# A change to a kernel

A Trainium2 kernel in raw Bass. Each change is traced through the code before it is run; then its result is given, and at the end why.

## The inputs

From the reference program:

~~~python
D_MODEL = 1024
BATCH = 1
SEQ = 512
DEPTH = 1
CHUNK = 64
CONV_W = D_MODEL
CONV_A_K = 3
LRU_W = D_MODEL
LRU_HEADS = 8
LRU_BW = LRU_W // LRU_HEADS
CONV_B_K = 4
LRU_C = 8.0
D_FF = 4 * D_MODEL
N_MOD = 6
N_IN = 3 * CONV_W + 2 * LRU_W + 2 * D_MODEL
EPS = 1e-6
SPLITS = (CONV_W, 2 * CONV_W, 3 * CONV_W, 3 * CONV_W + LRU_W,
          3 * CONV_W + 2 * LRU_W, 3 * CONV_W + 2 * LRU_W + D_MODEL)
kernel_name = "hybrid_shortconv_rglru_sandwich_adaln"
_drawn_inputs = setup_inputs
def setup_inputs(seed: int = 0) -> dict:
    key = jax.random.key(seed)
    ks = jax.random.split(key, 24)
    L, D = DEPTH, D_MODEL
    f32 = jnp.float32
    def nrm(k, shape, scale):
        return jax.random.normal(k, shape, f32) * scale
    u = jax.random.uniform(ks[15], (L, LRU_W), f32, 0.9, 0.999)
    return {
        "x": nrm(ks[0], (BATCH, SEQ, D), 1.0),
        "c": nrm(ks[1], (BATCH, D), 1.0),
        "w_mod": nrm(ks[2], (L, D, N_MOD * D), 0.5 * D ** -0.5),
        "b_mod": nrm(ks[3], (L, N_MOD * D), 0.02),
        "g_pre_mix": 1.0 + nrm(ks[4], (L, D), 0.02),
        "g_post_mix": 1.0 + nrm(ks[5], (L, D), 0.02),
        "w_in": nrm(ks[6], (L, D, N_IN), D ** -0.5),
        "conv_a_w": nrm(ks[7], (L, CONV_A_K, CONV_W), CONV_A_K ** -0.5),
        "conv_a_b": nrm(ks[8], (L, CONV_W), 0.02),
        "w_a_out": nrm(ks[9], (L, CONV_W, D), CONV_W ** -0.5),
        "conv_b_w": nrm(ks[10], (L, CONV_B_K, LRU_W), CONV_B_K ** -0.5),
        "conv_b_b": nrm(ks[11], (L, LRU_W), 0.02),
        "w_gate_r": nrm(ks[12], (L, LRU_HEADS, LRU_BW, LRU_BW), LRU_BW ** -0.5),
        "b_gate_r": nrm(ks[13], (L, LRU_W), 0.02),
        "w_gate_i": nrm(ks[14], (L, LRU_HEADS, LRU_BW, LRU_BW), LRU_BW ** -0.5),
        "b_gate_i": nrm(ks[16], (L, LRU_W), 0.02),
        "lru_lambda": jnp.log(u) - jnp.log1p(-u),
        "w_b_out": nrm(ks[17], (L, LRU_W, D), LRU_W ** -0.5),
        "w_o": nrm(ks[18], (L, D, D), D ** -0.5),
        "g_pre_mlp": 1.0 + nrm(ks[19], (L, D), 0.02),
        "g_post_mlp": 1.0 + nrm(ks[20], (L, D), 0.02),
        "w_mlp_up": nrm(ks[21], (L, D, D_FF), D ** -0.5),
        "w_mlp_down": nrm(ks[22], (L, D_FF, D), D_FF ** -0.5),
    }
def setup_inputs(seed=0):
    import zlib
    import numpy as np
    out = dict(_drawn_inputs(seed))
    spreads = {}
    factors = {'g_pre_mix': 5.911,
     'g_post_mix': 8.0,
     'conv_a_b': 64.0,
     'conv_b_b': 64.0,
     'b_gate_r': 200.0,
     'b_gate_i': 200.0,
     'g_pre_mlp': 28.139,
     'g_post_mlp': 104.964}
    for name, (base, spread) in spreads.items():
        noise = np.random.default_rng([zlib.crc32(name.encode()), seed]).standard_normal(out[name].shape)
        drawn = base * np.exp(spread * noise) if base else spread * noise
        out[name] = __import__('jax').numpy.asarray(drawn.astype(out[name].dtype))
    for name, factor in factors.items():
        out[name] = (out[name] * factor).astype(out[name].dtype)
    return out
~~~

## The kernel

This version passes the check below. Parts that the changes do not touch are left out, as marked.

~~~python
import concourse.bass as bass
from concourse import mybir
from contextlib import ExitStack
def hybrid_layer_kernel(nc, x, c, w_mod, b_mod, g_pre_mix, g_post_mix, w_in, conv_a_w, conv_a_b,
                        w_a_out, conv_b_w, conv_b_b, w_gate_r, b_gate_r, w_gate_i, b_gate_i,
                        lru_lambda, w_b_out, w_o, g_pre_mlp, g_post_mlp, w_mlp_up, w_mlp_down, out):
    f32 = mybir.dt.float32
    f32r = mybir.dt.float32r
    ALU = mybir.AluOpType
    ACT = mybir.ActivationFunctionType
    AX = mybir.AxisListType
    ds = bass.ds
    P = 128
    SEQ, D = x.shape[1], x.shape[2]
    NB = D // P
    TB = SEQ // P
    FB = w_mlp_up.shape[2] // P
    HALF = D // 2
# ... lines 19 to 30 left out
    PRODUCTS, SPLITS = 7, 4
    KHALF = FB // 2
    GROUP = 4
    DGROUPS = KHALF // GROUP
    CHUNKS = 2 * DGROUPS
# ... lines 36 to 42 left out
    w_sums = nc.dram_tensor("w_dn_sums", (4, CHUNKS, P, 2, HALF), f32, kind="Internal").ap()
    x_v = x[0].rearrange("(t p) d -> p t d", p=P)
    out_v = out[0].rearrange("(t p) d -> p t d", p=P)
    COL_B, COL_C, COL_V, COL_XB, COL_G, COL_UA, COL_UB = [j * D for j in range(7)]
    ctx = ExitStack()
    with ctx:
        def sem(name):
            return ctx.enter_context(nc.semaphore(name))
# ... lines 51 to 62 left out
        stat = sb("stat", [P, 16])
        eps_t = sb("eps_t", [P, 1])
        ysum = sb("ysum", [P, 3 * TB])
        zsum = sb("zsum", [P, 3 * TB])
        KIB = 1024
# ... lines 68 to 73 left out
        O_XS, O_HT, O_YA, O_YB, O_RING, O_RAW, O_HM, O_MB, O_MR, O_GS = [
# ... lines 75 to 77 left out
        xs = at("xs", [P, TB, D], O_XS)
# ... lines 79 to 81 left out
        wo2_hi = at("wo2_hi", [P, RING, D], O_HT, f32r)
        wo2_lo = at("wo2_lo", [P, RING, D], O_HT + 16 * KIB, f32r)
# ... lines 84 to 92 left out
        w_hi = at("w_hi", [P, RING, D], O_RING, f32r)
        w_lo = at("w_lo", [P, RING, D], O_RING + 16 * KIB, f32r)
        raw = at("raw", [P, RING, D], O_RAW)
        xnt = at("xnt", [P, NB, SEQ], O_HM)
        hm = at("hm", [P, NB, SEQ], O_HM)
        modb = at("modb", [P, 4 * D], O_MB)
        modb_lo = at("modb_lo", [P, 4 * D], O_MB, f32r)
        modb_hi = at("modb_hi", [P, HALF], O_XS + (NB - 1) * ROW, f32r)
        modb_hi_last = at("modb_hi_last", [P, HALF], O_HT, f32r)
        modraw = at("modraw", [P, 2, 2, HALF], O_MR)
        g_bc = at("g_bc", [P, 2, D], O_MR)
        gel = at("gel", [P, SEQ], O_GS)
        sig_a = at("sig_a", [P, SEQ], O_GS + ROW)
        picked = at("picked", [P, HALF // P, P], O_GS)[:, :, :]
        M0_BUFS = 14
        mod0_raw = [at(f"mod0_raw{b}", [P, 2, 2 * P], off) for b, off in
                    enumerate([O_YB + 2 * KIB * b for b in range(12)] + [O_MR + 2 * KIB * b for b in range(2)])]
        mod0 = at("mod0", [P, 2, D], O_YB + 24 * KIB)
# ... lines 111 to 117 left out
        xc, xc_hi, xc_lo, c_sb, ca, r_t, i_t, t_t, a_t, q_t = [
            at(nm, [P, SEQ], O_YB + ROW * k, f32r if nm in ("xc_hi", "xc_lo") else f32)
            for k, nm in enumerate("xc xc_hi xc_lo c_sb ca r_t i_t t_t a_t q_t".split())]
# ... lines 121 to 125 left out
        y1 = at("y1", [P, D], O_HM)
        xn2 = at("xn2", [P, D], O_HM + 4 * KIB)
        junk = at("junk", [P, D], O_HM + 12 * KIB)
        junk0 = at("junk0", [P, D], O_GS)
# ... lines 130 to 132 left out
        tx_hi = [at(f"tx_hi{i}", [P, NB // 2, TOK], off, f32r)
                 for i, off in enumerate((O_HM, O_HM + 4 * KIB, O_MB, O_MB + 8 * KIB))]
        tx_lo = [at(f"tx_lo{i}", [P, NB // 2, TOK], off, f32r)
                 for i, off in enumerate((O_HM + 8 * KIB, O_HM + 12 * KIB, O_MB + 4 * KIB, O_MR))]
        wop_hi = at("wop_hi", [P, PRODUCTS, QUAD], O_RING, f32r)
        wop_lo = at("wop_lo", [P, PRODUCTS, QUAD], O_RING + 16 * KIB, f32r)
# ... lines 139 to 152 left out
        hd_hi = at("hd_hi", [P, 2, GROUP, TOK], O_HM, f32r)
        hd_lo = at("hd_lo", [P, 2, GROUP, TOK], O_HM + 8 * KIB, f32r)
        raw_y = at("raw_y", [P, CHUNKS, D], O_YB)
        d_p1 = at("d_p1", [P, 2, HALF], O_MB)
        d_u2 = at("d_u2", [P, 2, HALF], O_MB + 4 * KIB)
        d_p5 = at("d_p5", [P, 2, HALF], O_MB + 8 * KIB)
        y2 = at("y2", [P, 2, D], O_MR)
        junk2 = at("junk2", [P, D], O_GS)
        ps = ctx.enter_context(nc.psum_tensor("ps", [P, 8, HALF], f32))
        B_R, B_I, B_T0, B_T1 = 4, 5, 6, 7
        C_GX, C_BS, C_BC, NEARLY = 0, NB, 2 * NB, 3 * NB
        C_GM, C_AB, C_BB, C_BR, C_BI, C_LAM, C_AW = [NEARLY + i * NB for i in range(7)]
        C_BW = C_AW + KA * NB
        NCOL = C_BW + KB * NB
        early = [(C_GX, g_pre_mix[0].rearrange("(b p) -> b p", p=P)),
                 (C_BS, b_mod[0, 0:2 * D].rearrange("(b p) -> b p", p=P))]
# ... lines 169 to 242 left out
        unit_done = sem("unit_done")
# ... lines 244 to 283 left out
        gm_ready = sem("gm_ready")
# ... lines 285 to 289 left out
        y_sq = sem("y_sq")
        y_sqrt = sem("y_sqrt")
        y_gained = sem("y_gained")
        y_rstd = sem("y_rstd")
# ... lines 294 to 313 left out
        prod_done = sem("prod_done")
# ... lines 315 to 323 left out
        d_copied = sem("d_copied")
        d_summed = sem("d_summed")
        hd_hi_ready = sem("hd_hi_ready")
        hd_lo_ready = sem("hd_lo_ready")
        z_out = sem("z_out")
# ... lines 329 to 338 left out
        def wo_count(k):
            return split_count(U_WO) + WO_ORDER.index(k)
# ... lines 341 to 359 left out
        def wait(eng, semaphore, count):
            if not isinstance(count, int) or count > 0:
                eng.wait_ge(semaphore, count)
        def mm3(dst, l_hi, l_lo, r_hi, r_lo, first, last, chained=False):
            nc.tensor.matmul(dst, l_hi, r_hi, start=first, stop=False, skip_group_check=chained)
            nc.tensor.matmul(dst, l_hi, r_lo, start=False, stop=False, skip_group_check=chained)
            return nc.tensor.matmul(dst, l_lo, r_hi, start=False, stop=last, skip_group_check=chained)
        OP_A11, OP_A12, OP_S2, OP_S1, OP_S3, OP_S4, OP_A22 = range(PRODUCTS)
        AFTER_P1, AFTER_P2, AFTER_P6, AFTER_P5, AFTER_P7, AFTER_P3, AFTER_P4 = range(1, PRODUCTS + 1)
        R1 = (4, 7)
# ... lines 370 to 378 stand in the diff
        down_raw = [raw[:, j, :] for j in range(RING)] + [raw_y[:, j, :] for j in RAW_Y]
        down_raw_in = raw_in + rows_in[0:CHUNKS]
        def rows_before(b):
            return 16 * len(range(b, NB * len(GROUPS), M0_BUFS))
        def chunk_count(i):
            turn, slot = divmod(i, RAW_SLOTS)
            return 16 * turn + (raw_count(U_DOWN) if slot < RING else rows_before(slot - RING) + 16)
        def w_dn_part(upper, right, c):
            k = KHALF * upper + 2 * c
            return w_dn_v[:, k:k + 2, right * HALF:(right + 1) * HALF]
        DOWN_PART = {D_A11: (0, 0), D_A12: (1, 0), D_A22: (1, 1)}
        def chunk_rows(i):
            p, c = divmod(i, CHUNKS)
            return w_sums[SUMS.index(p), c] if p in SUMS else w_dn_part(*DOWN_PART[p], c)
        def lane_count(l, n, step):
            return 16 * (2 * n - 1 + step + (l == 0))
        def sum_pieces():
            first = {D_S1: (0, 1), D_S3: (0, 0)}
            added = {D_S1: (1, 1), D_S2: (0, 0), D_S4: (1, 0), D_S3: (0, 1)}
            before = {D_S2: D_S1, D_S4: D_S2}
            for p in SUMS:
                for c in range(CHUNKS):
                    start = w_dn_part(*first[p], c) if p in first else w_sums[SUMS.index(before[p]), c]
                    yield w_sums[SUMS.index(p), c], start, w_dn_part(*added[p], c)
        def hid_part(upper, late, g):
            k = KHALF * upper + GROUP * g
            return hid[:, k:k + GROUP, late * TOK:(late + 1) * TOK]
        HD_PART = {D_A11: (0, 0), D_A12: (1, 0), D_S1: (0, 0), D_S2: (0, 0), D_S3: (0, 1), D_A22: (0, 0), D_S4: (1, 1)}
        HSUM_ORDER = (D_S1, D_S3, D_S2, D_A22)
        def wait_down(eng, p, tb):
            if tb == 0:
                eng.wait_ge(prod_done, PRODUCTS * NPAIR + p + 1)
            else:
                eng.wait_ge(unit_done, U_DOWN + CHUNKS * (p + 1))
        def hsum_count(p, g):
            return 4 + DGROUPS * HSUM_ORDER.index(p) + g + 1
        def copied_count(p, tb):
            return 2 * (D_A11, D_S1, D_S2).index(p) + tb + 1
        def summed_count(p, tb):
            return 2 * (D_S3, D_A12, D_S4).index(p) + tb + 1
        SUMMED_WITH = {D_S3: D_S1, D_A12: D_A11, D_S4: D_S2}
# ... lines 420 to 427 left out
        def load_vectors(eng, some, rows, base, semaphore):
            for off, vec in some:
                eng.dma_start(rows[off - base:off - base + vec.shape[0], :], vec).then_inc(semaphore, 16)
        block = ctx.enter_context(nc.Block())
        @block.sync
        def _(sp_eng):
            def load_unit(u, slot, src):
                wait(sp_eng, w_lo_ready, split_count(u - RING))
                sp_eng.sem_inc(loads_begun, 1)
                dst = raw[:, slot, :]
                if len(src.shape) == 3:
                    dst = dst.rearrange("p (k n) -> p k n", k=NB)
                sp_eng.dma_start(dst, src).then_inc(raw_in[slot], 16)
            def load_gates(n):
                wait(sp_eng, g_lo_ready, n)
                sp_eng.dma_start(graw[:, 0, :], w_gate_r[0, ds(n, 1)].rearrange("a p j -> p (a j)")).then_inc(graw_in, 16)
                sp_eng.dma_start(graw[:, 1, :], w_gate_i[0, ds(n, 1)].rearrange("a p j -> p (a j)")).then_inc(graw_in, 16)
            def load_mod0(g, m):
                r = NB * g + m
                if r >= M0_BUFS:
                    g0, m0 = divmod(r - M0_BUFS, NB)
                    if g0 == 0 and m0 < PE_ROWS:
                        sp_eng.wait_ge(mod0_rows, m0 + 1)
                    else:
                        sp_eng.wait_ge(mod0_acc, acc_count(g0, m0))
                k0 = GROUPS[g][0]
                src = w_mod_v[:, m, 0:2 * D].rearrange("p (a n) -> p a n", a=2)
                sp_eng.dma_start(mod0_raw[r % M0_BUFS][:, :, :], src[:, :, k0 * P:(k0 + 2) * P]).then_inc(rows_in[r % M0_BUFS], 16)
            def load_first_units(k):
                src = w_in_v[:, k, COL_C:COL_C + 3 * D].rearrange("p (j n) -> p j n", j=3)
                sp_eng.dma_start(raw0[:, k, :].rearrange("p (j n) -> p j n", j=3),
                                 src[:, :, 0:2 * P]).then_inc(raw0_in[k], 16)
            for t in range(TB):
                sp_eng.dma_start(xs[:, t, :], x_v[:, t, :]).then_inc(xr_in[t], 16)
# ... lines 462 to 464 left out
            load_vectors(sp_eng, vectors, vrows, NEARLY, vec_in)
# ... lines 466 to 473 left out
            sp_eng.dma_start(raw0b[:, :, :], w_in_v[:, :, COL_B:COL_B + 2 * P]).then_inc(raw0b_in, 16)
            def load_mix(n):
                for j, col in enumerate((COL_XB, COL_C, COL_V, COL_B)):
# ... lines 477 to 480 left out
            sp_eng.wait_ge(mod0_acc, acc_count(len(GROUPS) - 1, NB - 1))
            load_gates(0)
            load_gates(1)
            with sp_eng.Fori(3, NB) as n:
# ... lines 485 to 488 left out
            for j, (view, col) in enumerate(gate_cols):
                load_unit(U_GATE + j, j, view[:, :, ds(col, P)])
            def mod_and_next(n, nxt, nxt_cols):
                for j, (view, col) in enumerate(nxt_cols):
                    wait(sp_eng, mod_acc, 8 * n + 2 * j - 2)
                    sp_eng.sem_inc(loads_begun, 1)
                    sp_eng.dma_start(modraw[:, j % 2, :, :],
                                     w_mod_v[:, 2 * j:2 * j + 2, ds(2 * D + n * HALF, HALF)]).then_inc(modraw_in[j % 2], 16)
                    load_unit(U_GATE + 4 * n + 4 + j, j, view[:, :, ds(col + nxt * P, P)])
            mod_and_next(0, 1, gate_cols)
            with sp_eng.Fori(1, NB - 1) as n:
# ... lines 500 to 503 left out
            sp_eng.wait_ge(mod_acc, 8 * NB)
            sp_eng.dma_start(g_bc[:, 0, :], g_post_mix[0:1, :].to_broadcast([P, D])).then_inc(gbc_in, 16)
            sp_eng.dma_start(g_bc[:, 1, :], g_post_mlp[0:1, :].to_broadcast([P, D])).then_inc(gbc_in, 16)
            for k in range(NB):
                if k >= RING:
                    sp_eng.wait_ge(w_lo_ready, wo_count(k - RING))
                load_unit(U_WO + k, k % RING, w_o_v[:, k, :])
            sp_eng.wait_ge(m_f32, NB)
            for t in range(TB):
                sp_eng.dma_start(xs[:, t, :], x_v[:, t, :]).then_inc(xr_in[t], 16)
            for j in range(NCONV):
                load_unit(U_UP + j, j, w_up_v[:, :, j * P:(j + 1) * P])
            def load_pair(n, b):
                if isinstance(n, int) and n < 2:
                    sp_eng.wait_ge(w_lo_ready, split_count(U_UP + 2 * b + 1))
                else:
                    sp_eng.wait_ge(wop_lo_ready, SPLITS * (n - 1))
                sp_eng.sem_inc(loads_begun, 1)
                lower, upper = slice(0, NB // 2), slice(NB // 2, NB)
                f1, f2 = NCONV * P + 2 * n * P, NCONV * P + 2 * n * P + P
                for i, (ks, col) in enumerate(((lower, f2), (upper, f2), (lower, f1), (upper, f1))):
                    sp_eng.dma_start(up_raw[:, b, i, :].rearrange("p (k n) -> p k n", k=NB // 2),
# ... lines 526 to 528 left out
            with sp_eng.Fori(1, NPAIR // 2) as q:
                load_pair(2 * q, 0)
                load_pair(2 * q + 1, 1)
            def load_chunk(i):
                if i >= RAW_SLOTS:
                    sp_eng.wait_ge(w_lo_ready, split_count(U_DOWN + i - RAW_SLOTS))
                slot = i % RAW_SLOTS
                sp_eng.dma_start(down_raw[slot].rearrange("p (k n) -> p k n", k=2), chunk_rows(i)).then_inc(down_raw_in[slot], 16)
            for j in range(RING):
                sp_eng.wait_ge(wop_lo_ready, SPLITS * (NPAIR - 1 + j // 2))
                sp_eng.sem_inc(loads_begun, 1)
                load_chunk(j)
            load_chunk(RING)
            load_chunk(RING + 1)
            for j, product in enumerate((AFTER_P1, AFTER_P2, AFTER_P3)):
                sp_eng.wait_ge(prod_done, PRODUCTS * (NPAIR - 1) + product)
                load_chunk(RING + 2 + 2 * j)
                load_chunk(RING + 3 + 2 * j)
            for i in range(RAW_SLOTS, CHUNKS * PRODUCTS):
                p, c = divmod(i, CHUNKS)
                if p in SUMS and c == 0:
# ... lines 550 to 558 stand in the diff
        @block.gpsimd
        def _(pool):
            nc.gpsimd.memset(ident[:, :], 0.0).then_inc(const_ready, 1)
            pool.wait_ge(const_ready, 1)
            nc.gpsimd.affine_select(out=ident[:, :], in_=ident[:, :], compare_op=ALU.not_equal, fill=1.0,
                                    base=0, pattern=[[-1, P]], channel_multiplier=1).then_inc(const_ready, 1)
            nc.gpsimd.memset(ones[:, :], 1.0).then_inc(const_ready, 1)
            nc.gpsimd.memset(eps_t[:, :], EPS).then_inc(const_ready, 1)
            def first_units_lo(k):
                pool.wait_ge(w0_hi_ready, k + 1)
# ... lines 569 to 586 left out
            for i in range(4):
                pool.wait_ge(unit_done, 4 * NB // 2 + 4 * i)
                nc.gpsimd.memset(modb[:, i * D:(i + 1) * D], 0.0).then_inc(zeromb_ready, 1)
            pool.wait_ge(zeromb_ready, 4)
            pool.dma_start(modb[0:1, :], b_mod[0:1, 2 * D:6 * D]).then_inc(pool_in0, 16)
# ... lines 592 to 602 left out
        def _(act):
            A = nc.scalar.activation
            def split_hi(u, slot, u_free=None):
                if u_free is None:
                    u_free = 0 if isinstance(u, int) and u < N_FIRST + RING else u - RING + 1
                wait(act, unit_done, u_free)
# ... lines 609 to 613 left out
            A(ysum[:, 3 * TB - 1:3 * TB], eps_t[:, 0:1], ACT.Sigmoid)
            act.wait_ge(c_sum, 1)
            A(c_act[:, :], ps[:, B_T0, 0:NB], ACT.Sigmoid).then_inc(sig_c, 1)
            A(ysum[:, 3 * TB - 2:3 * TB - 1], eps_t[:, 0:1], ACT.Sqrt)
            for t in range(TB):
                act.wait_ge(xr_in[t], 16)
                wait(act, x_sq, t)
                A(junk0[:, :], xs[:, t, :], ACT.Square, accum_out=stat[:, t:t + 1]).then_inc(x_sq, 1)
                act.wait_ge(x_sq, t + 1)
                A(stat[:, 4 + t:5 + t], stat[:, t:t + 1], ACT.Sqrt, scale=1.0 / D, bias=eps_t[:, 0:1]).then_inc(x_sqrt, 1)
# ... lines 624 to 628 left out
            def modulate(k, g):
                act.wait_ge(col0_ready, col0_count(g))
                A(xnt[:, k, :], ps[:, k, :] if g == 0 else xnt[:, k, :], ACT.Identity, scale=s_mix[:, k:k + 1],
                  bias=mcol[:, k:k + 1]).then_inc(h_f32, 1)
# ... lines 633 to 662 left out
            def recurrence(n):
                act.wait_ge(gates_done, n + 1)
                bank_r, bank_i = gate_banks(n)
                A(r_t[:, :], ps[:, bank_r, :], ACT.Sigmoid, bias=cols[:, ds(C_BR + n, 1)]).then_inc(r_ready, 1)
                A(i_t[:, :], ps[:, bank_i, :], ACT.Sigmoid, bias=cols[:, ds(C_BI + n, 1)]).then_inc(i_ready, 1)
                act.wait_ge(r_ready, n + 1)
                A(t_t[:, :], r_t[:, :], ACT.Tanh, scale=k_pos[:, ds(n, 1)]).then_inc(t_ready, 1)
                A(a_t[:, :], r_t[:, :], ACT.Exp, scale=k_neg[:, ds(n, 1)]).then_inc(a_ready, 1)
                act.wait_ge(a_ready, n + 1)
                A(q_t[:, :], a_t[:, :], ACT.Square).then_inc(q_ready, 1)
            def recurrence_root(n):
                act.wait_ge(q2_ready, n + 1)
                A(q_t[:, :], q_t[:, :], ACT.Sqrt).then_inc(mult_ready, 1)
            def mix(n, after_xb, splits):
                xb_bank = bank(n, 0)
                act.wait_ge(unit_done, done(n, 0))
# ... lines 679 to 681 left out
                A(xc[:, :], ps[:, xb_bank, :], ACT.Identity, scale=cols[:, ds(C_BW + (KB - 1) * NB + n, 1)],
                  bias=cols[:, ds(C_BB + n, 1)]).then_inc(xc_tap, 1)
                first = isinstance(n, int)
                if first:
                    act.wait_ge(unit_done, done(n, 1))
# ... lines 687 to 695 left out
                if not first:
                    act.wait_ge(unit_done, 4 * n + 2)
# ... lines 698 to 703 left out
                A(ca[:, :], cvp[:, KA - 1:], ACT.Identity, scale=cols[:, ds(C_AW + (KA - 1) * NB + n, 1)],
                  bias=cols[:, ds(C_AB + n, 1)]).then_inc(ca_tap, 1)
# ... lines 706 to 721 left out
            def mod_hi(n, hi):
                A(hi[:, :], modb[:, ds(n * HALF, HALF)], ACT.Copy).then_inc(mod_hi_ready, 1)
            def mod_columns(n):
                A(modb[:, ds(n * HALF, HALF)], ps[:, B_T0, :], ACT.Copy).then_inc(mod_copied, 1)
            def gate(n):
                later = not isinstance(n, int)
                act.wait_ge(unit_done, U_GATE + 4 * n + 1)
# ... lines 729 to 735 left out
                act.wait_ge(unit_done, U_GATE + 4 * n + 2)
# ... lines 737 to 742 left out
                act.wait_ge(unit_done, U_GATE + 4 * n + 4)
# ... lines 744 to 758 left out
            def w_o_hi(k):
                j = k % RING
                if k >= RING:
                    act.wait_ge(unit_done, U_BOUT + k + 1)
# ... lines 763 to 774 left out
            def y_squares(t):
                if t < TB - 1:
                    act.wait_ge(y_done, t + 1)
                else:
                    act.wait_ge(unit_done, U_UP)
                for h in range(2):
                    A(junk[:, h * HALF:(h + 1) * HALF], ps[:, 2 * (t % 2) + h, :], ACT.Square,
                      accum_out=ysum[:, 2 * t + h:2 * t + h + 1]).then_inc(y_sq, 1)
                    if h == 0:
                        act.wait_ge(y_sq, 3 * t + 1)
                        A(ysum[:, 2 * TB + t:2 * TB + t + 1], ysum[:, 2 * t:2 * t + 1], ACT.Identity, scale=1.0 / D,
                          bias=eps_t[:, 0:1]).then_inc(y_sq, 1)
                act.wait_ge(y_sq, 3 * t + 3)
                A(stat[:, 12:13], ysum[:, 2 * t + 1:2 * t + 2], ACT.Sqrt, scale=1.0 / D,
                  bias=ysum[:, 2 * TB + t:2 * TB + t + 1]).then_inc(y_sqrt, 1)
            def up_split_hi(j):
                split_hi(U_UP + j, j, U_WO + j + 1)
            for t in range(TB):
# ... lines 793 to 798 left out
                A(junk[:, :], xs[:, t, :], ACT.Square, accum_out=stat[:, t:t + 1]).then_inc(x1_sq, 1)
                act.wait_ge(x1_sq, t + 1)
                A(stat[:, 13:14], stat[:, t:t + 1], ACT.Sqrt, scale=1.0 / D, bias=eps_t[:, 0:1]).then_inc(x1_sqrt, 1)
# ... lines 802 to 806 left out
                if t == 2:
                    act.wait_ge(gm_ready, 2)
                act.wait_ge(xn2_tr, t + 1)
                for k in range(NB // 2):
                    A(h2f[t // 2][:, k, t % 2 * P:(t % 2 + 1) * P], ps[:, B_R + 2 * (t % 2), k * P:(k + 1) * P], ACT.Identity,
                      scale=s_mlp[:, k:k + 1], bias=mcol[:, NB + k:NB + k + 1]).then_inc(h2_f32, 1)
                for part, semaphore in enumerate((h2_f32, h2_f32_dve)):
                    act.wait_ge(semaphore, NB // 2 * (t + 1))
# ... lines 815 to 817 left out
            def conv_hidden(j):
                act.wait_ge(unit_done, U_UP + j + 1)
# ... lines 820 to 822 left out
                A(hid[:, j, :], relu_t[:, j % 2, :], ACT.Square).then_inc(hid_ready, 1)
            def tx_split_hi(i, count):
                act.wait_ge(tx_f32, count)
# ... lines 826 to 837 left out
            def hidden_f1(n):
# ... lines 839 to 841 left out
                A(hid[:, ds(NCONV + 2 * n, 1), :], cf[:, 0:1, :], ACT.Square).then_inc(hid_ready, 1)
            def hidden_hi(a):
                p, g = divmod(a, DGROUPS)
                if a == 0:
                    act.wait_ge(prod_done, PRODUCTS * (NPAIR - 1) + AFTER_P6)
                elif a == 1:
                    act.wait_ge(prod_done, PRODUCTS * (NPAIR - 1) + AFTER_P5)
                else:
                    act.wait_ge(unit_done, U_DOWN + 2 * a - 2)
# ... lines 851 to 853 left out
                else:
                    act.wait_ge(hid_ready, KHALF * upper + GROUP * (g + 1))
                A(hd_hi[:, a % 2, :, :], hid_part(upper, late, g), ACT.Copy).then_inc(hd_hi_ready, 1)
            def down_hi(i):
                if i < RING:
                    act.wait_ge(prod_done, PRODUCTS * (NPAIR - 1) + (AFTER_P2, AFTER_P5, AFTER_P3, AFTER_P4)[i])
                else:
                    act.wait_ge(unit_done, U_DOWN + i - RING + 1)
                act.wait_ge(down_raw_in[i % RAW_SLOTS], chunk_count(i))
                A(w_hi[:, i % RING, :], down_raw[i % RAW_SLOTS], ACT.Copy).then_inc(w_hi_ready, 1)
            def down_copy(dst, p, tb):
                wait_down(act, p, tb)
                A(dst[:, tb, :], ps[:, D_BANK[p] + tb, :], ACT.Copy).then_inc(d_copied, 1)
            def hidden_f2_relu(n, b):
                act.wait_ge(prod_done, PRODUCTS * n + AFTER_P4)
                wait(act, hid_ready, NCONV + 2 * n)
                A(cf[:, 1, 0:TOK], ps[:, R1[b], 0:TOK], ACT.Relu, scale=-1.0).then_inc(cf2_relu, 1)
                act.wait_ge(c22_ready, n + 1)
                A(cf[:, 1, TOK:SEQ], c22_sb[:, :], ACT.Relu, scale=-1.0).then_inc(cf2_relu, 1)
            def hidden_f2(n):
                act.wait_ge(cf2_relu, 2 * n + 2)
                A(hid[:, ds(NCONV + 2 * n + 1, 1), :], cf[:, 1:2, :], ACT.Square).then_inc(hid_ready, 1)
            def pair(n, b, more):
                first = isinstance(n, int) and n == 0
                wait(act, prod_done, PRODUCTS * n)
                if first:
                    act.wait_ge(unit_done, U_UP + NCONV)
# ... lines 881 to 883 left out
                act.wait_ge(prod_done, PRODUCTS * n + AFTER_P1)
# ... lines 885 to 888 left out
                if more:
                    act.wait_ge(prod_done, PRODUCTS * n + AFTER_P2)
                    op_hi_a1(n + 1, 1 - b)
                act.wait_ge(prod_done, PRODUCTS * n + AFTER_P6)
# ... lines 893 to 896 left out
                act.wait_ge(prod_done, PRODUCTS * n + AFTER_P5)
# ... lines 898 to 906 left out
                if more:
                    act.wait_ge(prod_done, PRODUCTS * n + AFTER_P3)
# ... lines 909 to 916 left out
            conv_hidden(1)
            op_hi_s21(0)
            tx_split_hi(TX3, 2)
            conv_hidden(2)
            tx_split_hi(TX4, 4)
            op_hi_s34(0)
            conv_hidden(3)
            over_pairs(act, pair)
            down_hi(2)
            hidden_f2_relu(NPAIR - 1, 1)
# ... lines 927 to 932 stand in the diff
                if a == DGROUPS * D_S3:
                    down_copy(d_u2, D_S2, 0)
                down_hi(2 * a + 1)
                if a == DGROUPS * D_S3:
                    down_copy(d_u2, D_S2, 1)
                if a == DGROUPS * D_A12 + 2:
                    for tb in range(2):
                        down_copy(d_p1, D_A11, tb)
                    act.wait_ge(gm_ready, 2)
                    A(modb[:, 3 * D + HALF:4 * D], modb[:, 3 * D + HALF:4 * D], ACT.Identity, scale=-1.0).then_inc(gm_ready, 1)
# ... lines 943 to 972 stand in the diff
            def f(t):
                return t.bitcast(f32)
            def split_lo(u, slot):
                dve.wait_ge(w_hi_ready, split_count(u))
                V.tensor_tensor(w_lo[:, slot, :], raw[:, slot, :], f(w_hi[:, slot, :]), ALU.subtract).then_inc(w_lo_ready, 1)
            dve.wait_ge(sig_c, 1)
            V.tensor_tensor(c_act[:, :], c_act[:, :], ps[:, B_T0, 0:NB], ALU.mult).then_inc(cact, 1)
            dve.wait_ge(cact, 1)
            def softplus_step(i):
                if i == 0:
# ... lines 983 to 988 left out
                elif i == 2:
                    ins = V.tensor_tensor(sp[:, 2, :], sp[:, 1, :], sp[:, 3, :], ALU.mult)
                elif i == 3:
                    ins = V.tensor_tensor(sp[:, 3, :], sp[:, 2, :], sp[:, 2, :], ALU.mult)
                elif i == 4:
                    ins = V.tensor_scalar(sp[:, 4, :], sp[:, 3, :], 1.0 / 17, None, ALU.mult)
                elif 5 <= i < 12:
                    ins = V.scalar_tensor_tensor(sp[:, 4, :], sp[:, 4, :], 1.0 / (25 - 2 * i), sp[:, 3, :], ALU.add, ALU.mult)
                elif i == 12:
                    ins = V.scalar_tensor_tensor(sp[:, 4, :], sp[:, 4, :], 1.0, sp[:, 2, :], ALU.add, ALU.mult)
                elif i == 13:
                    ins = V.tensor_scalar(sp[:, 5, :], cols[:, C_LAM:C_LAM + NB], -LRU_C, 0.0, ALU.mult, ALU.max)
                elif i == 14:
                    ins = V.scalar_tensor_tensor(k_pos[:, :], sp[:, 4, :], 2.0 * LRU_C, sp[:, 5, :], ALU.mult, ALU.add)
                elif i == 15:
# ... lines 1004 to 1030 left out
            for t in range(TB):
                dve.wait_ge(x_sqrt, t + 1)
                V.reciprocal(stat[:, 8 + t:9 + t], stat[:, 4 + t:5 + t]).then_inc(x_rstd, 1)
                dve.wait_ge(x_rstd, t + 1)
                V.tensor_scalar(xs[:, t, :], xs[:, t, :], stat[:, 8 + t:9 + t], None, ALU.mult).then_inc(x_norm, 1)
# ... lines 1036 to 1059 left out
            def diagonal_product(src, count):
                wait(dve, diag_step, 2 * count)
                V.tensor_tensor(picked, src.rearrange("p (b j) -> p b j", j=P),
                                ident[:, None, :].to_broadcast([P, HALF // P, P]), ALU.mult).then_inc(diag_step, 1)
            def diagonal_sum(dst, count):
                dve.wait_ge(diag_step, 2 * count + 1)
# ... lines 1066 to 1077 left out
            def mix(n, after_conv, splits):
                first = isinstance(n, int)
                if first:
                    dve.wait_ge(unit_done, done(n, 2))
# ... lines 1082 to 1095 left out
                if not first:
                    dve.wait_ge(unit_done, 4 * n + 3)
# ... lines 1098 to 1111 left out
                dve.wait_ge(unit_done, done(n, 3))
# ... lines 1113 to 1128 left out
            def mod_lo(n, hi):
                dve.wait_ge(mod_hi_ready, n + 1)
                V.tensor_tensor(modb_lo[:, ds(n * HALF, HALF)], modb[:, ds(n * HALF, HALF)], f(hi[:, :]),
                                ALU.subtract).then_inc(mod_lo_ready, 1)
            def gate(n, after_g):
                def mod_chunk(j):
                    dve.wait_ge(modraw_in[j % 2], 16 * (2 * n + j // 2 + 1))
                    for a in range(2):
                        wait(dve, mod_acc, 8 * n + 2 * j + a)
                        V.scalar_tensor_tensor(modb[:, ds(n * HALF, HALF)], modraw[:, j % 2, a, :],
                                               c_act[:, 2 * j + a:2 * j + a + 1], modb[:, ds(n * HALF, HALF)],
# ... lines 1140 to 1151 left out
                dve.wait_ge(unit_done, U_GATE + 4 * n + 3)
# ... lines 1153 to 1166 left out
            for n in range(NB):
                dve.wait_ge(unit_done, U_BOUT + n + 1)
                dve.wait_ge(sigb_ready, n + 1)
                V.tensor_tensor(sig_b[:, n, :], sig_b[:, n, :], ps[:, n % RING, :], ALU.mult).then_inc(bout_scaled, 1)
                if n < RING:
                    dve.wait_ge(mod_copied, 6)
                    diagonal_product(modb[:, D + n * HALF:D + (n + 1) * HALF], n)
# ... lines 1174 to 1179 left out
                elif n == RING:
                    dve.wait_ge(gbc_in, 32)
                    dve.wait_ge(mod_copied, 8)
                    V.tensor_tensor(modb[:, 0:D], modb[:, 0:D], g_bc[:, 0, :], ALU.mult).then_inc(gm_ready, 1)
# ... lines 1184 to 1203 left out
            dve.wait_ge(gm_ready, 1)
            V.tensor_tensor(modb[:, 3 * D:4 * D], modb[:, 3 * D:4 * D], g_bc[:, 1, :], ALU.mult).then_inc(gm_ready, 1)
            dve.wait_ge(m_lo_ready, NB)
            for t in range(TB):
                for h in range(2):
                    dve.wait_ge(y_sq, 3 * t + 2 * h + 1)
                    V.tensor_tensor(y1[:, h * HALF:(h + 1) * HALF], ps[:, 2 * (t % 2) + h, :],
                                    modb[:, h * HALF:(h + 1) * HALF], ALU.mult).then_inc(y_gained, 1)
                dve.wait_ge(y_sqrt, t + 1)
                V.reciprocal(stat[:, 14:15], stat[:, 12:13]).then_inc(y_rstd, 1)
                dve.wait_ge(y_rstd, t + 1)
                dve.wait_ge(y_gained, 2 * t + 2)
                dve.wait_ge(xr_in[t], 32)
                V.scalar_tensor_tensor(xs[:, t, :], y1[:, :], stat[:, 14:15], xs[:, t, :], ALU.mult, ALU.add).then_inc(x1_ready, 1)
# ... lines 1218 to 1222 left out
                V.reciprocal(stat[:, 15:16], stat[:, 13:14]).then_inc(x1_rstd, 1)
                dve.wait_ge(x1_rstd, t + 1)
                wait(dve, xn2_tr, t)
                V.tensor_scalar(xn2[:, :], xs[:, t, :], stat[:, 15:16], None, ALU.mult).then_inc(xn2_ready, 1)
# ... lines 1227 to 1246 left out
            def tx_split_lo(i, count):
                dve.wait_ge(tx_hi_ready, count)
# ... lines 1249 to 1266 left out
            def pair(n, b, more):
# ... lines 1268 to 1275 left out
                dve.wait_ge(prod_done, PRODUCTS * n + AFTER_P2)
# ... lines 1277 to 1283 left out
                dve.wait_ge(prod_done, PRODUCTS * n + AFTER_P7)
# ... lines 1285 to 1289 left out
                else:
                    split_lo_down(0)
                    hidden_lo(0)
                dve.wait_ge(prod_done, PRODUCTS * n + AFTER_P3)
                dve.wait_ge(u2_copied, n + 1)
                V.tensor_tensor(cf[:, 0, TOK:SEQ], u2_sb[:, :], ps[:, R2[b], 0:TOK], ALU.add).then_inc(c12_ready, 1)
            def split_lo_down(i):
                dve.wait_ge(w_hi_ready, split_count(U_DOWN + i))
                V.tensor_tensor(w_lo[:, i % RING, :], down_raw[i % RAW_SLOTS], f(w_hi[:, i % RING, :]), ALU.subtract).then_inc(w_lo_ready, 1)
            def hidden_lo(a):
                p, g = divmod(a, DGROUPS)
                dve.wait_ge(hd_hi_ready, a + 1)
                V.tensor_tensor(hd_lo[:, a % 2, :, :], hid_part(*HD_PART[p], g), f(hd_hi[:, a % 2, :, :]),
                                ALU.subtract).then_inc(hd_lo_ready, 1)
            def hidden_sum(p, g):
                dve.wait_ge(hid_ready, KHALF * (p > 0) + GROUP * (g + 1))
                q11, q12, q21, q22 = [hid_part(upper, late, g) for upper in range(2) for late in range(2)]
                if p == D_A11:
                    ins = V.tensor_tensor(q11, q11, q12, ALU.subtract)
                elif p == D_A12:
                    dve.wait_ge(tx_f32, hsum_count(D_S1, g))
                    ins = V.tensor_tensor(q12, q22, q12, ALU.subtract)
                elif p == D_S1:
                    ins = V.scalar_tensor_tensor(q11, q11, -1.0, q22, ALU.mult, ALU.subtract)
                else:
                    ins = V.scalar_tensor_tensor(q11, q11, -1.0, q21, ALU.mult, ALU.subtract)
                ins.then_inc(tx_f32, 1)
# ... lines 1317 to 1327 left out
            tx_split_lo(TX3, 3)
            tx_split_lo(TX4, 4)
            over_pairs(dve, pair)
            split_lo_down(1)
            hidden_lo(1)
            hidden_sum(D_A11, 0)
            split_lo_down(2)
            split_lo_down(3)
            hidden_sum(D_A11, 1)
            def down_add(dst, p, tb):
# ... lines 1338 to 1386 stand in the diff
                pe.wait_ge(w_lo_ready, split_count(u))
                for k in range(NB):
                    last = mm3(ps[:, bank, :], w_hi[:, slot, k * P:(k + 1) * P], w_lo[:, slot, k * P:(k + 1) * P],
                               r_hi[:, k, :], r_lo[:, k, :], k == 0, k == NB - 1)
                last.then_inc(unit_done, 1)
            pe.wait_ge(c_in, 16)
            pe.wait_ge(const_ready, 2)
            nc.tensor.transpose(ps[:, B_T0, 0:NB], crows[:, :], ident[0:NB, 0:NB]).then_inc(c_sum, 1)
            def unread(count, dst):
                for _ in range(count):
# ... lines 1397 to 1445 left out
            for k in range(NB):
                pe.wait_ge(w0_lo_ready, k + 1)
                pe.wait_ge(h_lo, k + 1)
                for i, (j, col, n) in enumerate(FIRST_UNITS):
# ... lines 1450 to 1460 left out
                    if k == NB - 1:
                        last.then_inc(unit_done, 1)
# ... lines 1463 to 1515 left out
            def mod_columns(n, hi):
# ... lines 1517 to 1519 left out
                nc.tensor.matmul(ps[:, B_T0, :], ones[:, :].bitcast(f32r), modb_lo[:, ds(n * HALF, HALF)], start=False, stop=True).then_inc(mod_sum, 1)
# ... lines 1521 to 1524 left out
            for j, bank_sem in enumerate((gelu_ready, siga_ready, m_part, sigb_ready)):
# ... lines 1526 to 1543 left out
            for t in range(TB):
# ... lines 1545 to 1549 left out
                for k in order:
# ... lines 1551 to 1554 left out
                    for h in range(2):
                        cs = slice(h * HALF, (h + 1) * HALF)
                        last = mm3(ps[:, 2 * (t % 2) + h, :], m_hi[:, k, t * P:(t + 1) * P], m_lo[:, k, t * P:(t + 1) * P],
                                   wh[:, k % RING, cs], wl[:, k % RING, cs], k == order[0], k == order[-1])
                    if t == TB - 1:
                        last.then_inc(unit_done, 1)
# ... lines 1561 to 1564 left out
            def up_first(j, half, halfway=lambda: None):
# ... lines 1566 to 1576 left out
                if half == 1:
                    last.then_inc(unit_done, 1)
# ... lines 1579 to 1585 left out
            def product(op, x_hi, x_lo, bank, opens, closes):
# ... lines 1587 to 1590 left out
                last.then_inc(prod_done, 1)
# ... lines 1592 to 1622 left out
            over_pairs(pe, pair)
            def down(a, tb, ks):
                p, g = divmod(a, DGROUPS)
                for k in ks:
                    i = 2 * a + k // 2
                    if k % 2 == 0:
                        pe.wait_ge(w_lo_ready, split_count(U_DOWN + i))
                    cs = slice(k % 2 * HALF, (k % 2 + 1) * HALF)
                    mm = mm3(ps[:, D_BANK[p] + tb, :], hd_hi[:, a % 2, k, tb * P:(tb + 1) * P],
                             hd_lo[:, a % 2, k, tb * P:(tb + 1) * P], w_hi[:, i % RING, cs], w_lo[:, i % RING, cs],
# ... lines 1633 to 1642 stand in the diff
                if a == DGROUPS * D_S1:
                    pe.wait_ge(c11_ready, NPAIR - 1)
# ... lines 1645 to 1662 stand in the diff
_OUTS = [((1, 512, 1024), 'float32')]
def kernel(**inputs):
    import numpy as _np
    import concourse.bacc as _bacc
    from concourse import mybir as _mybir
    from concourse.bass_utils import run_bass_kernel_spmd as _run
    nc = _bacc.Bacc("TRN2", target_bir_lowering=False, num_devices=1)
    arrays, args = {}, []
    for name in _INS:
        a = _np.ascontiguousarray(inputs[name])
        arrays[f"in_{name}_dram"] = a
        args.append(nc.dram_tensor(f"in_{name}_dram", a.shape, _mybir.dt.from_np(a.dtype), kind="ExternalInput").ap())
    for i, (shape, dtype) in enumerate(_OUTS):
# ... lines 1676 to 1680 left out
~~~

## The check

Each version is built for the chip and then run in the instruction-level simulator with its race detector on. The run must end, and the outputs must be finite and agree with the reference within bounds. A version can fail by a data race, a semaphore race, a deadlock, NaN or inf, wrong values, a read of memory that it has not written, or a refusal by the build. The simulator fills memory that was never written with NaN and refuses most reads of bytes that still belong to an earlier tile.

## Change 1, to the kernel above

~~~diff
--- before.py
+++ after.py
@@ -370,9 +370,11 @@
         R2 = (5, 0)
         R3 = (6, 1)
         TX2, TX1, TX3, TX4 = range(4)
-        D_A11, D_A12, D_S1, D_S2, D_S3, D_A22, D_S4 = range(PRODUCTS)
+        D_A11, D_A12, D_S1, D_S2, D_S3, D_S4, D_A22 = range(PRODUCTS)
         DR1, DR3, DR2 = 2, 4, 6
-        D_BANK = (DR1, DR3, DR2, DR1, DR1, DR1, DR2)
+        D_BANK = (DR1, DR3, DR2, DR1, DR1, DR2, DR1)
+        D_END = DGROUPS * D_A22
+        Z_ORDER = (2, 3, 0, 1)
         SUMS = (D_S1, D_S2, D_S3, D_S4)
         RAW_SLOTS = RING + CHUNKS
         RAW_Y = (2, 6, 0, 4, 1, 5, 3, 7)
@@ -550,9 +552,9 @@
                     for l in range(2):
                         sp_eng.wait_ge(pool_in[l], lane_count(l, (SUMS.index(p) + 1) * CHUNKS // 2, 1))
                 load_chunk(i)
-            for t in range(TB):
+            for i, t in enumerate(Z_ORDER):
                 for h in range(2):
-                    sp_eng.wait_ge(z_out, 2 * t + h + 1)
+                    sp_eng.wait_ge(z_out, 2 * i + h + 1)
                     sp_eng.dma_start(out_v[:, t, h * HALF:(h + 1) * HALF],
                                      xs[:, t, h * HALF:(h + 1) * HALF]).then_inc(out_done, 16)
             sp_eng.wait_ge(out_done, 16 * 2 * TB)
@@ -927,6 +929,19 @@
             down_hi(3)
             hidden_f1(NPAIR - 1)
             hidden_f2(NPAIR - 1)
+            def z_square(t, h, src):
+                A(junk2[:, h * HALF:(h + 1) * HALF], src, ACT.Square,
+                  accum_out=zsum[:, 2 * t + h:2 * t + h + 1]).then_inc(y_sq, 1)
+            def z_first(t, h, src, count):
+                z_square(t, h, src)
+                act.wait_ge(y_sq, 3 * TB + count)
+                A(zsum[:, 2 * TB + t:2 * TB + t + 1], zsum[:, 2 * t + h:2 * t + h + 1], ACT.Identity, scale=1.0 / D,
+                  bias=eps_t[:, 0:1]).then_inc(y_sq, 1)
+            def z_second(t, h, src, count):
+                z_square(t, h, src)
+                act.wait_ge(y_sq, 3 * TB + count)
+                A(stat[:, 12 + t:13 + t], zsum[:, 2 * t + h:2 * t + h + 1], ACT.Sqrt, scale=1.0 / D,
+                  bias=zsum[:, 2 * TB + t:2 * TB + t + 1]).then_inc(y_sqrt, 1)
             for a in range(2, DGROUPS * PRODUCTS):
                 hidden_hi(a)
                 down_hi(2 * a)
@@ -943,30 +958,21 @@
                 if a == DGROUPS * D_S2 + 2:
                     for tb in range(2):
                         down_copy(d_p5, D_S1, tb)
-            def z_square(t, h, src):
-                A(junk2[:, h * HALF:(h + 1) * HALF], src, ACT.Square,
-                  accum_out=zsum[:, 2 * t + h:2 * t + h + 1]).then_inc(y_sq, 1)
-            def z_first(t, h, src, count):
-                z_square(t, h, src)
-                act.wait_ge(y_sq, 3 * TB + count)
-                A(zsum[:, 2 * TB + t:2 * TB + t + 1], zsum[:, 2 * t + h:2 * t + h + 1], ACT.Identity, scale=1.0 / D,
-                  bias=eps_t[:, 0:1]).then_inc(y_sq, 1)
-            def z_second(t, h, src, count):
-                z_square(t, h, src)
-                act.wait_ge(y_sq, 3 * TB + count)
-                A(stat[:, 12 + t:13 + t], zsum[:, 2 * t + h:2 * t + h + 1], ACT.Sqrt, scale=1.0 / D,
-                  bias=zsum[:, 2 * TB + t:2 * TB + t + 1]).then_inc(y_sqrt, 1)
+                if a == DGROUPS * D_S4 + 3:
+                    for t in range(2, TB):
+                        act.wait_ge(d_summed, summed_count(D_S3, t - 2))
+                        z_first(t, 1, d_p5[:, t - 2, :], 2 * (t - 2) + 1)
+                if a == D_END + 3:
+                    for t in range(2, TB):
+                        act.wait_ge(d_summed, summed_count(D_S4, t - 2))
+                        z_second(t, 0, d_u2[:, t - 2, :], 4 + t - 1)
+                if a == D_END + 5:
+                    for t in range(2):
+                        act.wait_ge(d_summed, summed_count(D_A12, t))
+                        z_first(t, 0, d_p1[:, t, :], 6 + 2 * t + 1)
             for t in range(2):
-                act.wait_ge(d_summed, summed_count(D_A12, t))
-                z_first(t, 0, d_p1[:, t, :], 3 * t + 1)
                 wait_down(act, D_A22, t)
-                z_second(t, 1, ps[:, DR1 + t, :], 3 * t + 3)
-            for t in range(2, TB):
-                act.wait_ge(d_summed, summed_count(D_S3, t - 2))
-                z_first(t, 1, d_p5[:, t - 2, :], 6 + 2 * (t - 2) + 1)
-            for t in range(2, TB):
-                act.wait_ge(d_summed, summed_count(D_S4, t - 2))
-                z_second(t, 0, d_u2[:, t - 2, :], 10 + t - 1)
+                z_second(t, 1, ps[:, DR1 + t, :], 10 + t + 1)
         @block.vector
         def _(dve):
             V = nc.vector
@@ -1338,49 +1344,51 @@
                 wait_down(dve, p, tb)
                 dve.wait_ge(d_copied, copied_count(SUMMED_WITH[p], tb))
                 V.tensor_tensor(dst[:, tb, :], dst[:, tb, :], ps[:, D_BANK[p] + tb, :], ALU.add).then_inc(d_summed, 1)
-            for a in range(2, DGROUPS * PRODUCTS):
-                p, g = divmod(a, DGROUPS)
-                hidden_lo(a)
-                split_lo_down(2 * a)
-                if a == DGROUPS * D_A22:
-                    down_add(d_p5, D_S3, 0)
-                split_lo_down(2 * a + 1)
-                if a == DGROUPS * D_A22:
-                    down_add(d_p5, D_S3, 1)
-                if p <= D_S2:
-                    hidden_sum(p, g)
-                if a == DGROUPS * D_A22 + 2:
-                    for tb in range(2):
-                        down_add(d_p1, D_A12, tb)
             def z_gain(t, h, src):
                 cs = slice(h * HALF, (h + 1) * HALF)
                 V.tensor_tensor(y2[:, t % 2, cs], src, modb[:, 3 * D + h * HALF:3 * D + (h + 1) * HALF],
                                 ALU.mult).then_inc(y_gained, 1)
             def z_rows(t, gained):
-                dve.wait_ge(y_sqrt, TB + t + 1)
+                dve.wait_ge(y_sqrt, TB + Z_ORDER.index(t) + 1)
                 V.reciprocal(stat[:, t:t + 1], stat[:, 12 + t:13 + t]).then_inc(y_rstd, 1)
-                dve.wait_ge(y_rstd, TB + t + 1)
+                dve.wait_ge(y_rstd, TB + Z_ORDER.index(t) + 1)
                 dve.wait_ge(y_gained, 2 * TB + gained)
                 for h in range(2):
                     cs = slice(h * HALF, (h + 1) * HALF)
                     V.scalar_tensor_tensor(xs[:, t, cs], y2[:, t % 2, cs], stat[:, t:t + 1], xs[:, t, cs],
                                            ALU.mult, ALU.add).then_inc(z_out, 1)
-            dve.wait_ge(gm_ready, 3)
+            for a in range(2, DGROUPS * PRODUCTS):
+                p, g = divmod(a, DGROUPS)
+                hidden_lo(a)
+                split_lo_down(2 * a)
+                if a == DGROUPS * D_S4:
+                    down_add(d_p5, D_S3, 0)
+                split_lo_down(2 * a + 1)
+                if a == DGROUPS * D_S4:
+                    down_add(d_p5, D_S3, 1)
+                if p <= D_S2:
+                    hidden_sum(p, g)
+                if a == DGROUPS * D_S4 + 2:
+                    for tb in range(2):
+                        down_add(d_p1, D_A12, tb)
+                if a == D_END + 2:
+                    for tb in range(2):
+                        down_add(d_u2, D_S4, tb)
+                if D_END + 3 <= a < D_END + 5:
+                    t = a - D_END - 1
+                    dve.wait_ge(gm_ready, 3)
+                    dve.wait_ge(d_summed, summed_count(D_S4, t - 2))
+                    z_gain(t, 1, d_p5[:, t - 2, :])
+                    z_gain(t, 0, d_u2[:, t - 2, :])
+                if D_END + 5 <= a < D_END + 7:
+                    z_rows(a - D_END - 3, 2 * (a - D_END - 4))
             for t in range(2):
-                dve.wait_ge(d_summed, summed_count(D_A12, t))
+                dve.wait_ge(z_out, 2 * t + 2)
                 z_gain(t, 0, d_p1[:, t, :])
-                dve.wait_ge(y_sq, 3 * TB + 3 * t + 3)
+            for t in range(2):
+                dve.wait_ge(y_sq, 3 * TB + 10 + t + 1)
                 z_gain(t, 1, ps[:, DR1 + t, :])
-                z_rows(t, 2 * t + 2)
-            for t in range(2, TB):
-                dve.wait_ge(d_summed, summed_count(D_S3, t - 2))
-                dve.wait_ge(z_out, 2 * (t - 2) + 2)
-                z_gain(t, 1, d_p5[:, t - 2, :])
-            for t in range(2, TB):
-                down_add(d_u2, D_S4, t - 2)
-                dve.wait_ge(d_summed, summed_count(D_S4, t - 2))
-                z_gain(t, 0, d_u2[:, t - 2, :])
-                z_rows(t, t + 5)
+                z_rows(t, 7 + t)
         @block.tensor
         def _(pe):
             def column_unit(u, slot, r_hi, r_lo, bank):
@@ -1633,10 +1641,21 @@
                              p in (D_A11, D_A12, D_S1) and g + k == 0, g == DGROUPS - 1 and k == GROUP - 1, True)
                 return mm
             DOWN_AFTER = {D_S2: (d_copied, copied_count(D_A11, 0)), D_S3: (d_copied, copied_count(D_S2, 0)),
-                          D_A22: (d_summed, summed_count(D_S3, 0)), D_S4: (d_copied, copied_count(D_S1, 0))}
+                          D_S4: (d_copied, copied_count(D_S1, 0)), D_A22: (d_summed, summed_count(D_S3, 0))}
+            def down_block(a, tb):
+                p, g = divmod(a, DGROUPS)
+                if g == 0 and p in DOWN_AFTER:
+                    semaphore, count = DOWN_AFTER[p]
+                    pe.wait_ge(semaphore, count + tb)
+                if tb == 0:
+                    mm = down(a, tb, range(GROUP))
+                    if g == DGROUPS - 1:
+                        mm.then_inc(prod_done, 1)
+                else:
+                    down(a, tb, range(GROUP // 2)).then_inc(unit_done, 1)
+                    down(a, tb, range(GROUP // 2, GROUP)).then_inc(unit_done, 1)
             pe.wait_ge(relu_ready, NCONV)
-            for a in range(DGROUPS * PRODUCTS):
-                p, g = divmod(a, DGROUPS)
+            for a in range(D_END + DGROUPS - 2):
                 if a == DGROUPS * D_A12:
                     pe.wait_ge(cf2_relu, 2 * NPAIR - 3)
                     pe.wait_ge(c12_ready, NPAIR - 1)
@@ -1645,18 +1664,12 @@
                     pe.wait_ge(cf2_relu, 2 * NPAIR - 1)
                 pe.wait_ge(hd_lo_ready, a + 1)
                 for tb in range(2):
-                    if g == 0 and p in DOWN_AFTER:
-                        semaphore, count = DOWN_AFTER[p]
-                        pe.wait_ge(semaphore, count + tb)
+                    down_block(a, tb)
+            for tb in range(2):
+                for a in range(D_END + DGROUPS - 2, D_END + DGROUPS):
                     if tb == 0:
-                        mm = down(a, tb, range(GROUP))
-                    else:
-                        down(a, tb, range(GROUP // 2)).then_inc(unit_done, 1)
-                        mm = down(a, tb, range(GROUP // 2, GROUP))
-                    if g == DGROUPS - 1:
-                        mm.then_inc(unit_done if tb else prod_done, 1)
-                    elif tb == 1:
-                        mm.then_inc(unit_done, 1)
+                        pe.wait_ge(hd_lo_ready, a + 1)
+                    down_block(a, tb)
 _INS = ['x', 'c', 'w_mod', 'b_mod', 'g_pre_mix', 'g_post_mix', 'w_in', 'conv_a_w', 'conv_a_b',
         'w_a_out', 'conv_b_w', 'conv_b_b', 'w_gate_r', 'b_gate_r', 'w_gate_i', 'b_gate_i',
         'lru_lambda', 'w_b_out', 'w_o', 'g_pre_mlp', 'g_post_mlp', 'w_mlp_up', 'w_mlp_down']
~~~

### Trace

1. The diff in order.
   - Constants: S4 becomes product 5 and A22 product 6. `D_BANK` has its last two entries swapped. `D_END = DGROUPS * D_A22` and `Z_ORDER = (2, 3, 0, 1)` are new.
   - Sync: the output DMAs follow `Z_ORDER`, waiting on `z_out`.
   - ACT: the `z_*` helpers move above the loop. `z_first` and `z_second` calls move into iterations chosen by `a`. A tail of two `z_second` calls remains. Semaphores are `y_sq`, `y_sqrt`; buffers are `zsum`, `stat`, `junk2`, `d_p5`, `d_u2`, `d_p1`.
   - DVE: `down_add`, `z_gain` and `z_rows` move into iterations chosen by `a`, with a new tail. Semaphores are `d_summed`, `y_gained`, `y_rstd`, `z_out`.
   - PE: `DOWN_AFTER` is reordered, `down_block` is new, and the last two groups run tb 0 first and then tb 1.

2. Sizes. `D_FF` is 4096, so `FB` = 32, `KHALF` = 16, `GROUP` = 4, `DGROUPS` = 4 and `CHUNKS` = 8. The eight entries of `RAW_Y` agree with `CHUNKS` = 8. Groups run from 0 to 27. S1 is 8 to 11, S2 12 to 15, S3 16 to 19, S4 20 to 23, A22 24 to 27. `D_END` = 24.

3. Do the banks still hold the right sums? `DR1` (banks 2, 3) gathers A11, S2, S3, A22. `DR2` (6, 7) gathers S1 and S4. `DR3` (4, 5) holds A12. Under the new numbering, `D_BANK[5]` is `DR2` for S4 and `D_BANK[6]` is `DR1` for A22. Start flags are given only for A11, A12 and S1, each the first product in its banks. The sums are unchanged.

4. Do PE writes wait for the readers of a bank? Copies run in the order A11 (a = 6), S1 (a = 14), S2 (a = 16), giving `d_copied` 1 to 6. S4 waits for 3 + tb, which covers the S1 copy out of `DR2`. A22 waits for `d_summed` 1 + tb, the S3 adds that read `DR1`. DVE performs those adds at a = 20, A12 at a = 22 and S4 at a = 26, matching `summed_count` values 1 to 6. No conflict appears here.

5. Can the S3 adds at a = 20 block? `down_add(d_p5, D_S3, 0)` needs the `prod_done` of group 19, tb 0. That group needs `hd_lo_ready` 20 and chunks 38 and 39, which DVE issued in its a = 19 iteration. The tb 1 add needs `unit_done` at `U_DOWN + 40`, the end of the same group. It proceeds.

6. Ring reuse in the PE tail. Groups 26 and 27 need chunks 52 to 55, which fill four slots. `down_hi(55)` waits for `U_DOWN + 52`, the end of group 25. `hidden_hi(27)` also waits for `U_DOWN + 2 * 27 - 2` = `U_DOWN + 52`. Both precede the tail, so tb 0 of both groups can run first. After it, `prod_done` gets its seventh down increment. The tb 1 halves then bring `unit_done` to `U_DOWN + 56`, as `wait_down(A22, 1)` asks. PE finishes.

7. Hidden sums. `if p <= D_S2` still selects products 0 to 3, and the `HSUM_ORDER` indices are by name. `hidden_sum(S2, g)` overwrites `q11` after `hidden_lo` of the same group, whose wait on `hd_hi_ready` covers the ACT read. A22 uses it later than before. Lines 851-853 are left out, so the exact wait there is not visible.

8. ACT counts on `y_sq`. The y phase leaves 3 * TB = 12. At a = `DGROUPS * D_S4 + 3` = 23, `z_first` for t = 2 raises 13, waits for 12 + 1, then raises 14. For t = 3 it raises 15, waits for 12 + 3, then raises 16. At a = `D_END + 3` = 27, `z_second` raises 17 and waits for 12 + 5, then raises 18 and waits for 12 + 6. These agree, and `y_sqrt` reaches TB + 2.

9. Which iteration runs the remaining `z_first` calls? The line is `if a == D_END + 5`, that is a = 29. The enclosing loop is `for a in range(2, DGROUPS * PRODUCTS)`, that is 2 to 27. Can 29 be reached? Seven products of four groups stop at 27, so the body never executes. The calls for t = 0 and 1 are therefore never emitted, and their four `y_sq` increments are missing.

10. ACT tail. After `wait_down(act, D_A22, 0)`, `z_second(0, 1, ..., 11)` issues a square that takes `y_sq` from 18 to 19. It then waits for 12 + 11 = 23. The other printed increments of `y_sq` are ACT's own, later in its queue. ACT stops here for ever, before the Sqrt that would read the unwritten `zsum` column 8.

11. DVE, the same test. `if D_END + 3 <= a < D_END + 5` covers 27 and 28, of which only 27 exists. It gives t = 2 and two gains. `gm_ready` 3 comes from ACT's a = 6 iteration, and `d_summed` 5 from a = 26, so this body completes. The gains for t = 3 are never emitted.

12. `if D_END + 5 <= a < D_END + 7` covers 29 and 30, both out of range, so `z_rows` for t = 2 and 3 is never emitted. `z_out` is incremented only inside `z_rows`. The DVE tail begins with `dve.wait_ge(z_out, 2 * t + 2)`, that is 2 at t = 0, while `z_out` is 0. Its only later producers are the `z_rows(t, 7 + t)` calls behind this wait on the same queue. DVE stops independently of ACT.

13. Sync then waits for `z_out` to reach 1 for row block 2 and never issues an output DMA. Three engines are left waiting and none can raise the others.

14. Could another fault come first? Bank 2 is read by ACT while PE writes bank 3 in the tail, which are different banks. The S4 sums in `w_sums` are needed one product earlier, but `lane_count` is by `SUMS.index`, with the wait at c = 0. The pool's own lines are left out. The build sees only ordinary operands, and the skipped `if` bodies raise nothing there.

15. Weighing. The `z_out` wait and the `y_sq` wait each lack increments on every schedule, since Python never emits the producers. Nothing printed gives an earlier race or wrong read. The forecast is that the run reaches the end of the down projection and then stands still.

Verdict before the run: it deadlocks (chance of passing: 2 in 100).

### Result

The version deadlocked.

~~~text
DeadlockException: Deadlock detected!
simulate(): machine quiescent with 13 timeline(s) still parked — deadlock:
  Core 0: DVE waits for an instruction of its own.
  The program has branches, so an instruction said to be still to come may never run.
  Core 0: DVE is stuck at I-3224 (TensorTensor, kernel.py:1349): z_out (Sem254) is 0 and must be >= 2. DVE I-3233 (TensorScalarPtr, kernel.py:1358) would add 1, but comes 5 instructions after this wait, on the same engine; 3 more instructions would add to it.
  Core 0: ACT is stuck at I-2026 (Activation, kernel.py:943): y_sq (Sem216) is 19 and must be >= 23. ACT I-2028 (Activation, kernel.py:933) would add 1, but comes 1 instruction after this wait, on the same engine.
  Core 0: SP is stuck at I-700 (DMACopy, kernel.py:558): z_out (Sem254) is 0 and must be >= 1. DVE I-3
~~~

## Trying a fix

Steps 9 to 12 found it: the loops end at a = 27, so ACT emits no `z_first` for t = 0 or 1 and sticks at `y_sq` 19 of 23. DVE emits no `z_rows` for t = 2 or 3 and sticks at `z_out` 0 of 2; SP follows at 0 of 1. A repair must fit the whole chain into a = 24 to 27.

~~~diff
--- before.py
+++ after.py
@@ -963,9 +963,9 @@
                         act.wait_ge(d_summed, summed_count(D_S3, t - 2))
                         z_first(t, 1, d_p5[:, t - 2, :], 2 * (t - 2) + 1)
-                if a == D_END + 3:
+                if a == D_END + 1:
                     for t in range(2, TB):
                         act.wait_ge(d_summed, summed_count(D_S4, t - 2))
                         z_second(t, 0, d_u2[:, t - 2, :], 4 + t - 1)
-                if a == D_END + 5:
+                if a == D_END + 2:
                     for t in range(2):
                         act.wait_ge(d_summed, summed_count(D_A12, t))
@@ -1372,15 +1372,15 @@
                     for tb in range(2):
                         down_add(d_p1, D_A12, tb)
-                if a == D_END + 2:
+                if a == D_END:
                     for tb in range(2):
                         down_add(d_u2, D_S4, tb)
-                if D_END + 3 <= a < D_END + 5:
-                    t = a - D_END - 1
+                if a == D_END + 1:
                     dve.wait_ge(gm_ready, 3)
-                    dve.wait_ge(d_summed, summed_count(D_S4, t - 2))
-                    z_gain(t, 1, d_p5[:, t - 2, :])
-                    z_gain(t, 0, d_u2[:, t - 2, :])
-                if D_END + 5 <= a < D_END + 7:
-                    z_rows(a - D_END - 3, 2 * (a - D_END - 4))
+                    for t in range(2, TB):
+                        dve.wait_ge(d_summed, summed_count(D_S4, t - 2))
+                        z_gain(t, 1, d_p5[:, t - 2, :])
+                        z_gain(t, 0, d_u2[:, t - 2, :])
+                if D_END + 2 <= a < D_END + 4:
+                    z_rows(a - D_END, 2 * (a - D_END - 1))
             for t in range(2):
                 dve.wait_ge(z_out, 2 * t + 2)
~~~

The S4 adds fall at 24, both gains at 25, and `z_rows` at 26 and 27. ACT takes its square roots at 25 and the `z_first` calls at 26. `y_sq` then reaches 22 before the tail and `z_out` reaches 4. The new risk is a circular wait: DVE at 24 waits for group 23, whose operands are already issued, and ACT at 25 waits for that DVE work. Left-out lines could still hide a race over the reused buffers, which seems unlikely. Chance of passing: 88 in 100.

The patched version passed the check.

The pass confirms that both chains now complete and the outputs agree; the patched version was not run on a chip. It cures the fault: every call that the change put inside the loops is now emitted by `a` = 27. The chain did not have to fit into `a` = 24 to 27, as the try says; calls placed after the loops would be emitted too. The S4 adds now stand at 24, so DVE waits for group 23 before `hidden_lo(25)`. That call needed the end of group 23 already: it waits for `hd_hi_ready` 26, and `hidden_hi(25)` waits for `U_DOWN + 48`. No hunk was tested alone. No other printed place needs mending.

## Why change 1 failed

The rule comes from the code: a wait is met only if the increments it counts are emitted where they can run before it, and a test that no trip of the loop satisfies emits none. Before the change the `z_first` and `z_rows` calls stood in loops over t after the main loop, so each was emitted. The Trainium skill's page on debugging hangs lists unsatisfiable semaphore waits as a cause of hangs, so a chip would likely hang too (not run).

The trace in hindsight. The forecast was right. Step 9 decided it, and steps 10, 12 and 13 followed it to the three waits that the message prints. Step 11's omission, the t = 3 gains, belongs to the same slip; the patched version emits both pairs of gains at a = 25. Steps 7 and 14 rest partly on left-out ACT and Pool lines, and both say so. The patched version keeps the product order and the PE tail of the change, and its pass settles those doubts for the simulator only.

To carry over. When work is moved into loop iterations chosen by tests such as `a == D_END + k`, check that each chosen value lies within the loop's range, and count for each wait the semaphore increments that are emitted where they can run before it.
